# A change to a kernel

A Trainium2 kernel in raw Bass. Each change is traced through the code before it is run; then its result is given, and at the end why.

## The inputs

From the reference program:

~~~python
D_MODEL = 1024
BATCH = 1
SEQ = 256
DEPTH = 2
DEC_BATCH = 1
DEC_SEQ = 64
PAST_LEN = 512
CHUNK = 64
N_A_LAYERS = DEPTH // 2
N_B_LAYERS = DEPTH - N_A_LAYERS
N_DENSE = (DEPTH + 1) // 2
N_MOE = DEPTH // 2
GDN_HEADS = 8
GDN_DK = 128
GDN_DV = 128
GDN_QK_W = GDN_HEADS * GDN_DK
GDN_V_W = GDN_HEADS * GDN_DV
GDN_CONV_DIM = 2 * GDN_QK_W + GDN_V_W
GDN_IN_W = GDN_CONV_DIM + GDN_V_W + 2 * GDN_HEADS
CONV_W = 4
FOX_HEADS = 16
FOX_HEAD_DIM = D_MODEL // FOX_HEADS
FOX_W = FOX_HEADS * FOX_HEAD_DIM
KV_PROJ_W = 2 * FOX_W + FOX_HEADS
Q_BLOCK = 128
D_FF = 2816
N_EXPERTS = 8
TOP_K = 2
D_FF_EXPERT = 2816
NORM_EPS = 1e-6
kernel_name = "yoco_gdn_fox_stream_step"
~~~

The reference program's inputs, by name, type and shape:

~~~text
x_prompt: float32 [1, 256, 1024]
x_sample: float32 [1, 64, 1024]
c_prompt: float32 [1, 1024]
c_sample: float32 [1, 1024]
cache_k: float32 [1, 512, 16, 64]
cache_v: float32 [1, 512, 16, 64]
cache_logf: float32 [1, 512, 16]
state_delta: float32 [1, 1, 8, 128, 128]
state_conv: float32 [1, 1, 3, 3072]
ada_w: float32 [2, 1024, 6144]
ada_b: float32 [2, 6144]
pre_mix_g: float32 [2, 1024]
post_mix_g: float32 [2, 1024]
pre_ffn_g: float32 [2, 1024]
post_ffn_g: float32 [2, 1024]
gdn_w_in: float32 [1, 1024, 4112]
gdn_conv_w: float32 [1, 4, 3072]
gdn_a_log: float32 [1, 8]
gdn_dt_bias: float32 [1, 8]
gdn_o_gain: float32 [1, 128]
gdn_w_out: float32 [1, 1024, 1024]
kv_norm_g: float32 [1024]
kv_ada_w: float32 [1024, 2048]
kv_ada_b: float32 [2048]
kv_w: float32 [1024, 2064]
kv_b_f: float32 [16]
fox_w_q: float32 [1, 1024, 1024]
fox_w_o: float32 [1, 1024, 1024]
ffn_w_gate: float32 [1, 1024, 2816]
ffn_w_up: float32 [1, 1024, 2816]
ffn_w_down: float32 [1, 2816, 1024]
moe_router_w: float32 [1, 1024, 8]
moe_router_b: float32 [1, 8]
moe_w_gate: float32 [1, 8, 1024, 2816]
moe_w_up: float32 [1, 8, 1024, 2816]
moe_w_down: float32 [1, 8, 2816, 1024]
~~~

## The kernel

This version passes the check below. Parts that the changes do not touch are left out, as marked.

~~~python
import numpy as np
# ... lines 2 to 8 stand in the diff
U32 = mybir.dt.uint32
ACT = mybir.ActivationFunctionType
AX = mybir.AxisListType
P = 128
D = 1024
KT = D // P
TP, TS = 256, 64
T = TP + TS
STREAMS = ((0, TP), (TP, TS))
TOKEN_TILES = ((0, 128), (128, 128), (256, 64))
PAST = 512
H, DK = 8, 128
GC = 2 * H + H // 2
QKV_T = 3 * H
GDN_IN = 4 * D + 2 * H
CONV = 4
FH, FD = 16, 64
FF = 2816
FT = FF // P
# ... lines 28 to 32 left out
AHEAD = 2
# ... lines 34 to 40 left out
ADA_EARLY = 5
class Signal:
    def __init__(self, sem):
        self.sem, self.n = sem, 0
    def take(self, count):
        before = self.n
        self.n += count
        return before
class Serial:
    def __init__(self, sem):
        self.sem, self.n = sem, 0
# ... lines 52 to 68 left out
FF_CHUNK = 512
# ... lines 70 to 90 left out
def slab_list(i):
# ... lines 92 to 101 left out
    for f in range(FT):
# ... lines 103 to 124 left out
def ring_order(first, n_slabs):
    before = {first["ffn_up"] + AHEAD: ADA_EARLY, first["kv_w"] + AHEAD: ADA_EARLY + 1}
    order = []
    for n in range(n_slabs):
        if n in before:
            order += [("ada", ADA_GROUP * before[n] + j) for j in range(ADA_GROUP)]
        order.append(("w", n))
    return order
class Kernel:
    def __init__(self, nc, ctx, i, o):
# ... lines 135 to 158 left out
        self.ps = [ctx.enter_context(nc.psum_tensor(f"bank{b}", [P, 512], F32)) for b in range(8)]
        self.raw_full = [self.sem(f"raw_full{s}") for s in range(RAW)]
        self.raw_split = self.sem("raw_split")
        self.hi_ready = self.sem("hi_ready")
        self.split_read = self.sem("split_read")
        self.ada_full = [self.sem(f"ada_full{s}") for s in range(2 * SPL)]
        self.ada_read = self.sem("ada_read")
        self.ada_copied, self.ada_turned, self.ada_kept = self.sem("ada_copied"), self.sem("ada_turned"), self.sem("ada_kept")
# ... lines 167 to 169 left out
        self.sig = {n: Signal(self.sem(f"mix_{n}")) for n in ("scaled", "added", "squared", "summed", "part", "logs", "root", "coef",
                                                              "times", "by_act", "by_dve", "hi", "lo", "crossed", "grown", "old", "turned", "copied")}
# ... lines 172 to 181 left out
    def sb(self, name, shape, dt=F32):
        return self.ctx.enter_context(self.nc.sbuf_tensor(name, shape, dt))
    def sem(self, name):
        return self.ctx.enter_context(self.nc.semaphore(name))
    def split_buffers(self, stack, name):
        self.w_hi, self.w_lo = (stack.enter_context(self.nc.sbuf_tensor(f"{part}_{name}", [P, SPL, SLAB], F32R, side="right", align_bytes=128))
                                for part in ("w_hi", "w_lo"))
    def ada_buffers(self, stack, name):
        ring = stack.enter_context(self.nc.sbuf_tensor(f"ada_{name}", [P, 2 * SPL, SLAB], F32, side="right", align_bytes=128))
# ... lines 191 to 223 left out
    def split_hi(self, act, n):
# ... lines 225 to 228 left out
        act.activation(self.w_hi[:, n % SPL, 0:words], self.raw[:, self.slot(n), 0:words], ACT.Copy).then_inc(self.hi_ready, 1)
    def split_lo(self, dve, n):
        words = self.used(n)
        dve.wait_ge(self.raw_full[self.slot(n)], self.full_count(n))
        dve.wait_ge(self.hi_ready, n + 1)
# ... lines 234 to 245 left out
            sp.wait_ge(self.ada_read, n - 2 * SPL + 1)
        sp.dma_start(self.ada_ring[n % (2 * SPL)], self.ada_src[n]).then_inc(self.ada_full[n % (2 * SPL)], 16)
    def ada_tile(self, n):
        if ("ada", n) in self.place:
            return self.raw[:, self.place["ada", n] % RAW, :].rearrange("p (k n) -> p k n", n=512)
        return self.ada_ring[n % (2 * SPL)]
    def ada_arrived(self, pe, n):
        if ("ada", n) in self.place:
            p = self.place["ada", n]
            pe.wait_ge(self.raw_full[p % RAW], self.full_at(p))
# ... lines 256 to 262 stand in the diff
        self.ada_done = {"pe": 0, "act": 0, "dve": 0}
    def ada_unit(self, eng, count):
        for _ in range(min(count, self.ada_total - self.ada_done[eng])):
            g, j = divmod(self.ada_done[eng], ADA_GROUP + 1)
            self.ada_done[eng] += 1
            g += self.ada_first
            yield g, j, g * ADA_GROUP + j
            if j == ADA_GROUP and count < ADA_GROUP:
                return
    def ada_pe(self, pe, count=1):
# ... lines 273 to 303 left out
    def three(self, pe, out, w_hi, w_lo, x_hi, x_lo, start, stop):
        pe.matmul(out, w_hi, x_hi, start=start, stop=False)
        pe.matmul(out, w_hi, x_lo, start=False, stop=False)
        return pe.matmul(out, w_lo, x_hi, start=False, stop=stop)
# ... lines 308 to 310 left out
    def x_normed(self, kt, s):
        return self.ps[1 + kt // 2][:, kt % 2 * TP:kt % 2 * TP + TP] if s == 0 else self.ps[5][:, kt * TS:(kt + 1) * TS]
    def gain(self, name, layer=0):
# ... lines 314 to 318 left out
SH_M, SC_M, GT_M, SH_F, SC_F, GT_F = range(6)
KV_MOD = N_ADA
def setup_phase(k):
    nc, i = k.nc, k.i
    x_tok = k.y_tok
    with nc.sbuf_tensor("row_squares", [P, D], F32) as row_squares, \
            nc.sbuf_tensor("rows_a", [112, P], F32) as rows_a, \
            nc.sbuf_tensor("rows_b", [89, P], F32) as rows_b, \
            nc.sbuf_tensor("conv_rows", [7, QKV_T * P], F32) as conv_rows, \
            nc.sbuf_tensor("block_masks", [P, 6, P], F32) as masks, \
            nc.sbuf_tensor("x_squares", [P, 3], F32) as ss, nc.sbuf_tensor("x_diag", [P, 3, P], F32) as diag, \
            nc.semaphore("rows_in") as rows_in, nc.semaphore("first_in") as first_in, nc.semaphore("x_root") as root, nc.semaphore("x_diag_ready") as diag_ready, \
            nc.semaphore("small_in") as small_in, nc.semaphore("const_ready") as const_ready, \
            nc.semaphore("turned") as turned, nc.semaphore("copied") as copied, \
            nc.semaphore("c_cleared") as cleared, nc.semaphore("c_ready") as cond_ready, nc.Block() as block:
# ... lines 334 to 409 left out
        def _(pe):
            def turn(n):
# ... lines 412 to 414 left out
                for q, src in enumerate(ins):
                    last = pe.transpose(k.ps[6 + n % 2][:, q * width:(q + 1) * width], src, k.ident[0:src.shape[0], 0:src.shape[0]])
# ... lines 417 to 464 left out
        def _(dve):
# ... lines 466 to 474 left out
            def copy(n):
                ins, width, dst = turns[n]
                dve.wait_ge(turned, n + 1)
                src = k.ps[6 + n % 2][:, 0:len(ins) * width].rearrange("p (q n) -> p q n", n=width)
# ... lines 479 to 495 left out
class Renewal:
    def __init__(self, k, gain, scale, shift, halves=True, residual=True):
        self.k, self.gain, self.scale, self.shift, self.hi, self.lo = k, gain, scale, shift, None, None
        self.residual, self.rstd = residual, k.rstd
        self.k_coef = k.coef_next if residual else k.coef
        take = {n: s.take for n, s in k.sig.items()}
        self.coef0, self.times0 = take["coef"](1), take["times"](KT // 2)
        self.by_act0, self.by_dve0 = take["by_act"](len(BY_ACT)), take["by_dve"](KT - len(BY_ACT))
        if halves:
            self.hi0, self.lo0 = take["hi"](KT), take["lo"](KT)
    def into(self, hi, lo):
        self.hi, self.lo = hi, lo
        return self
# ... lines 509 to 511 left out
        sig = self.k.sig
# ... lines 513 to 517 left out
        k, sig = self.k, self.k.sig
# ... lines 519 to 524 left out
        k, sig = self.k, self.k.sig
# ... lines 526 to 533 left out
    def coefs(self, dve):
        k = self.k
        k.dve_chain.on(dve)(dve.tensor_scalar(self.k_coef[:], self.scale, 1.0, None, ALU.add))
        dve.tensor_tensor(self.k_coef[:], self.k_coef[:], self.gain.unsqueeze(2).to_broadcast([P, KT, 2]), ALU.mult).then_inc(k.sig["coef"].sem, 1)
# ... lines 538 to 548 left out
    def act(self, act):
        k, sig = self.k, self.k.sig
        act.wait_ge(sig["coef"].sem, self.coef0 + 1)
        def high(kt):
            if self.hi is None:
# ... lines 554 to 567 left out
    def dve(self, dve):
        k, sig = self.k, self.k.sig
        run = k.dve_chain.on(dve)
        def low(kt):
            if self.hi is not None:
# ... lines 573 to 598 left out
class Halves:
    def __init__(self, k, src, hi, lo):
        self.k, self.src, self.hi, self.lo = k, src, hi, lo
        self.hi0, self.lo0 = k.sig["hi"].take(KT), k.sig["lo"].take(KT)
    def ready(self, pe, kt):
        pe.wait_ge(self.k.sig["lo"].sem, self.lo0 + kt + 1)
    def act(self, act):
        for kt in range(KT):
            act.activation(self.hi[:, kt, :], self.src[:, kt, :], ACT.Copy).then_inc(self.k.sig["hi"].sem, 1)
    def dve(self, dve):
# ... lines 609 to 615 stand in the diff
    k.emptied_count += 2 * KT
    take = {n: sig[n].take for n in sig}
    coef0, root0 = take["coef"](1), take["root"](2)
    squared0 = take["squared"](KT)
    summed0, crossed0, grown0, old0 = take["summed"](KT - 2), take["crossed"](KT + 1), take["grown"](KT - 1), take["old"](2 * KT - 1)
# ... lines 621 to 628 stand in the diff
        def _(sp):
            if row_out is not None:
                sp.wait_ge(k.stores[0], k.n_store[0])
            last = k.at(n0 + n_slabs - 1)
            k.load_through(sp, last + (AHEAD if modulation else RAW))
            if row_out is not None:
                sp.wait_ge(sig["copied"].sem, copied0 + QKV_T // 4)
                for q in range(QKV_T // 4):
                    for s in range(2):
                        rows = slice(32 * (q % 4) + 3 * s, 32 * (q % 4) + 3 * s + 3)
                        k.store(sp, 0, k.o["conv"][s][0, 0][:, 512 * q:512 * q + 512], row_out[rows, q // 4, :])
            if modulation:
                k.load_through(sp, last + AHEAD + ADA_GROUP + 2)
            if row_out is not None:
                sp.wait_ge(k.stores[0], k.n_store[0])
        @block.tensor
        def _(pe):
# ... lines 646 to 651 stand in the diff
                pe.matmul(old_bank, k.ones[:], old_sum, start=True, stop=True)
            def modulate(count):
                if modulation:
                    k.ada_pe(pe, count)
            def begin_modulation(s, step):
# ... lines 657 to 663 stand in the diff
            pe.matmul(sum_bank, k.ones[:], y_sum, start=True, stop=False)
            pe.wait_ge(sig["squared"].sem, squared0 + KT)
            pe.matmul(sum_bank, k.ones[:], k.squares[:, (KT - 1) % 2, :], start=False, stop=True).then_inc(sig["part"].sem, 1)
            modulate(2 if row_out is None else 1)
            pe.wait_ge(sig["crossed"].sem, crossed0 + KT)
            pe.matmul(cross_bank, k.ones[:], cross_sum, start=True, stop=True)
            pe.wait_ge(sig["grown"].sem, grown0 + KT - 1)
            pe.matmul(grown_bank, k.ones[:], grown_sum, start=True, stop=True).then_inc(sig["part"].sem, 1)
            modulate(3)
# ... lines 673 to 679 stand in the diff
                    act.wait_ge(k.split_read, n0 + (t // 2 + 1) * len(n_k))
                if t >= 3:
                    act.wait_ge(sig["summed"].sem, summed0 + t - 2)
                if t == 0:
                    act.wait_ge(sig["old"].sem, old0 + 2 * KT - 1)
                act.activation(y_sum if t == 0 else k.squares[:, t % 2, :], bank[:, 0:T], ACT.Square).then_inc(sig["squared"].sem, 1)
                for s, (c0, n) in enumerate(STREAMS):
                    last = act.activation(k.yT[:, t, c0:c0 + n], bank[:, c0:c0 + n], ACT.Copy, scale=k.coef[:, t, s:s + 1])
                last.then_inc(emptied, 1)
                if t >= 3:
                    act.wait_ge(sig["grown"].sem, grown0 + t - 2)
                into = grown_sum if t == 0 else grown[t % 2]
                for s, (c0, n) in enumerate(STREAMS):
                    last = act.activation(into[:, c0:c0 + n], bank[:, c0:c0 + n], ACT.Square, scale=k.coef[:, t, s:s + 1])
# ... lines 694 to 699 left out
            for s in range(n_slabs):
                if s >= 1 and s % len(n_k) == 0:
                    stats(2 * (s // len(n_k)) - 2)
                    stats(2 * (s // len(n_k)) - 1)
# ... lines 704 to 707 left out
            act.wait_ge(sig["part"].sem, part0 + 2)
            run(act.activation(r_y, sum_bank, ACT.Ln, scale=1.0 / D, bias=k.eps[:]))
# ... lines 710 to 714 left out
        def _(dve):
# ... lines 716 to 734 left out
            renewal.coefs(dve)
            dve.tensor_tensor(k.coef[:], gate, gain.unsqueeze(2).to_broadcast([P, KT, 2]), ALU.mult).then_inc(sig["coef"].sem, 1)
            for s in range(n_slabs):
                if s >= 1 and s % len(n_k) == 0:
                    sum_up(2 * (s // len(n_k)) - 2)
                    sum_up(2 * (s // len(n_k)) - 1)
                k.ahead_lo(dve, n0 + s + AHEAD)
                if s == 0 and row_out is not None:
                    for q in range(QKV_T // 4):
                        rows = slice(32 * (q % 4), 32 * (q % 4) + 6)
                        dve.tensor_copy(row_out[rows, q // 4, :], k.ps[6 + q // 4][rows, :]).then_inc(sig["copied"].sem, 1)
# ... lines 746 to 753 left out
            dve.wait_ge(sig["part"].sem, part0 + 3)
            run(dve.tensor_tensor(cross, grown_bank, r_y, ALU.mult))
            run(dve.scalar_tensor_tensor(cross, cross_bank, 2.0, cross, ALU.mult, ALU.add))
            run(dve.tensor_tensor(cross, cross, r_y, ALU.mult))
            run(dve.tensor_tensor(cross, cross, old_bank, ALU.add))
            dve.tensor_scalar(cross, cross, 0.0, None, ALU.max).then_inc(sig["crossed"].sem, 1)
def dense_tiles(k, pe, n0, n_slabs, n_k, x_hi, x_lo, banks, bank_free, x_ready=None, turn=None, aside=None, half_done=None, last_slab=None):
    for s in range(n_slabs):
        group, g = divmod(s, len(n_k))
        m = n0 + s
        pe.wait_ge(k.raw_split, m + 1)
        w_hi = k.slab_view(k.w_hi, m % SPL, 0, 256, n_k[g], 256)
        w_lo = k.slab_view(k.w_lo, m % SPL, 0, 256, n_k[g], 256)
        if g == 0:
            bank_free(2 * group)
            bank_free(2 * group + 1)
        if last_slab is not None and s == n_slabs - 1:
            last_slab()
        steps = [(half, q) for half in range(2) for q in range(n_k[g])]
        if x_ready is not None and s == 0:
            steps = [(half, q) for q in range(n_k[g]) for half in range(2)]
        for half, q in steps:
            tile, kt, c = 2 * group + half, sum(n_k[:g]) + q, slice(half * P, (half + 1) * P)
            if x_ready is not None and s == half == 0:
                x_ready(kt)
            last = k.three(pe, banks[tile % len(banks)][:, 0:T], w_hi[:, q, c], w_lo[:, q, c], x_hi[:, kt, :],
                           x_lo[:, kt, :], start=(kt == 0), stop=(kt == sum(n_k) - 1))
            if half_done is not None and s == n_slabs - 1 and half == 0 and q == n_k[g] - 1:
                last.then_inc(half_done, 1)
            if aside is not None:
                aside(s, n_k[g] * half + q)
        last.then_inc(k.split_read, 1)
        if turn is not None and s < 3:
            turn(2 * s)
            turn(2 * s + 1)
def modulated(k, pe):
    def after(s, step):
        if s == 1 and step == 2 * KT - 1:
            k.ada_pe(pe, 1)
    return after
def conv_phase(k, h32, h_hi, h_lo, qkv, z_silu, last_rows, lnb, g):
    nc, n0, n_slabs = k.nc, k.first["w_in"], 16
# ... lines 796 to 799 left out
    with nc.sbuf_tensor("xp", [P, 4, T + 6], F32) as xp, nc.sbuf_tensor("conv_acc", [P, 2, T + 3], F32) as acc, \
            nc.semaphore("z_ready") as z_ready, \
            nc.semaphore("xp_ready") as xp_ready, nc.semaphore("xp_ctx") as xp_ctx, nc.semaphore("conv_done") as conv_done, \
            nc.semaphore("conv_step") as conv_step, nc.semaphore("silu_done") as silu_done, \
            nc.semaphore("rows_kept") as rows_kept, nc.sbuf_tensor("gate_a", [P, 2, GC], F32) as ta, \
            nc.semaphore("ba_done") as ba_done, nc.semaphore("a_ready") as a_ready, nc.semaphore("exp_ready") as exp_ready, \
            nc.Block() as block:
        psum = k.ps[7][:, 0:2 * GC].rearrange("p (two j) -> p two j", two=2)
# ... lines 808 to 810 left out
        def _(sp):
            for n in range(n0 + 3, n0 + n_slabs):
# ... lines 813 to 817 left out
        def _(pe):
            def bank_free(tile):
                if tile - 6 >= QKV_T:
                    pe.wait_ge(z_ready, tile - 5 - QKV_T)
                elif tile >= 6:
                    pe.wait_ge(xp_ready, tile - 5)
            def gate_products(s, step):
                if not GATES_AT <= s < GATES_AT + 2:
                    return
                n = 2 * KT * (s - GATES_AT) + step
# ... lines 828 to 840 left out
            dense_tiles(k, pe, n0, n_slabs, [KT], h_hi, h_lo, k.ps[0:6], bank_free,
# ... lines 842 to 845 left out
        def _(act):
# ... lines 847 to 850 left out
            def finish(s):
                act.wait_ge(k.split_read, n0 + s + 1)
                for t in (2 * s, 2 * s + 1):
                    bank = k.ps[t % 6]
                    if t < QKV_T:
# ... lines 856 to 859 left out
                        act.activation(xp[:, t % 4, TP + 6:T + 6], bank[:, TP:T], ACT.Copy).then_inc(xp_ready, 1)
                    else:
                        act.activation(z_silu[:, t - QKV_T, :], bank[:, 0:T], ACT.Silu).then_inc(z_ready, 1)
            for kt in range(KT):
                act.wait_ge(scaled, scaled0 + kt + 1)
                act.activation(h_hi[:, kt, :], h32[:, kt, :], ACT.Copy).then_inc(hi_done, 1)
# ... lines 866 to 868 left out
            for s in range(n_slabs):
# ... lines 870 to 876 left out
                if s == GATES_AT + 3:
                    chain = k.act_chain.on(act)
                    act.wait_ge(a_ready, 1)
# ... lines 880 to 886 left out
        def _(dve):
# ... lines 888 to 901 left out
            for kt in range(KT + 1):
# ... lines 903 to 907 left out
                if kt:
                    dve.wait_ge(hi_done, hi0 + kt)
                    dve.tensor_tensor(h_lo[:, kt - 1, :], h32[:, kt - 1, :], h_hi[:, kt - 1, :], ALU.subtract).then_inc(lo_done, 1)
            k.ahead_lo(dve, n0 + AHEAD - 1)
            for s in range(n_slabs):
# ... lines 913 to 917 left out
                if s == GATES_AT + 2:
                    dve.wait_ge(ba_done, 1)
                    run(dve.tensor_copy(lnb[:], psum[:, 0, :]))
                    dve.tensor_tensor(g[:], psum[:, 1, :], k.dt_bias[:], ALU.add).then_inc(a_ready, 1)
# ... lines 922 to 937 left out
def unit_phase(k, qkv):
    nc, pieces = k.nc, 2 * H * T // 512
    flat = qkv[:, 0:2 * H, :].rearrange("p t n -> p (t n)")
    sig = k.sig
# ... lines 942 to 945 left out
    with nc.sbuf_tensor("unit_sq", [P, 4, 512], F32) as sq, nc.sbuf_tensor("unit_inv", [P, pieces, 512], F32) as inv, \
# ... lines 947 to 952 left out
        def _(act):
            act.preload_act_table_set(LOG_EXP)
            for j in range(pieces):
                act.wait_ge(summed, summed0 + j + 1)
                act.activation(inv[:, j, :], k.ps[1 + j % 4][:], ACT.Ln, bias=k.eps[:]).then_inc(logs, 1)
# ... lines 958 to 962 left out
        def _(pe):
            for j in range(pieces):
# ... lines 965 to 967 left out
                pe.matmul(k.ps[1 + j % 4][:], k.ones[:], sq[:, j % 4, :], start=True, stop=True).then_inc(summed, 1)
# ... lines 969 to 982 left out
def delta_phase(k, qkv, lnb, g, oT, z_silu, hi, lo, last_rows):
# ... lines 984 to 988 left out
    with ExitStack() as mem:
        def sb(name, shape):
            return mem.enter_context(nc.sbuf_tensor(name, shape, F32))
        def sem(name):
            return mem.enter_context(nc.semaphore(name))
# ... lines 994 to 1017 left out
        sig = k.sig
# ... lines 1019 to 1027 left out
        block = mem.enter_context(nc.Block())
        b = k.ps
        U = (0, 1, 2)
        S = 2
# ... lines 1032 to 1037 left out
        sum_bank = (b[2], b[3], b[4], b[3], b[4])
# ... lines 1039 to 1047 left out
        both = (lower, upper)
# ... lines 1049 to 1057 left out
        def by64(bank, nh=H):
# ... lines 1059 to 1088 left out
        def _(pe):
# ... lines 1090 to 1147 left out
            def product(j):
# ... lines 1149 to 1156 left out
                bank = by64(p_bank(j))
# ... lines 1158 to 1177 left out
            def off(c):
                pe.wait_ge(xy_ready, item(LEVELS, c) + 1)
                bank = by64((b[7], b[2])[c])
# ... lines 1181 to 1183 left out
            def join(c):
                pe.wait_ge(join_ready, c + 1)
                pe.wait_ge(w_ready, len(steps))
                bank = by64((b[1], b[7])[c])
# ... lines 1188 to 1266 left out
            def norm_sum(n):
# ... lines 1268 to 1271 left out
                pe.matmul(sum_bank[n][:], k.ones[:], sq[n], start=True, stop=True).then_inc(summed, 1)
# ... lines 1273 to 1278 left out
            for half in range(2):
                for h in range(4 * half, 4 * half + 4):
                    bank = by128((b[1], b[7])[half])
# ... lines 1282 to 1293 left out
        def _(dve):
# ... lines 1295 to 1408 left out
            def gate(n):
# ... lines 1410 to 1462 left out
        def _(act):
            def exps(u):
# ... lines 1465 to 1468 left out
                e, banks = et_of(u), (b[1], b[2])
# ... lines 1470 to 1476 left out
                if u < S:
                    for half in range(2):
                        last = act.activation(eg[:, 512 * half:512 * half + 512], banks[half][:], ACT.Exp)
# ... lines 1480 to 1492 left out
            def rows_out(u, banks):
                for half in range(heads_of[u] // 4):
                    last = act.activation(v_tok[u][:, 4 * half:4 * half + 4, :], by128(banks[half]), ACT.Copy)
# ... lines 1496 to 1539 left out
            def invert(n):
                act.wait_ge(summed, summed0 + n + 1)
                act.activation(inverse[n], sum_bank[n][:], ACT.Ln, scale=1.0 / DK, bias=k.eps[:]).then_inc(logs, 1)
# ... lines 1543 to 1547 left out
            act.wait_ge(k.ada_read, ADA_EARLY * ADA_GROUP)
# ... lines 1549 to 1567 left out
def copy_phase(k, n0, n_slabs, n_k, x_hi, x_lo, dst, scale=1.0, renewal=None, rows=None, caches=None, modulation=False):
    nc = k.nc
    groups = n_slabs // len(n_k)
    emptied, emptied0 = k.emptied, k.emptied_count
    k.emptied_count += 2 * groups
    with nc.Block() as block:
        @block.sync
        def _(sp):
            if caches is not None:
                caches.sp(sp)
            if rows is not None:
                rows.far_bias.load(sp, 0, 2, rows.far_bias.first)
            k.load_through(sp, k.at(n0 + n_slabs - 1) + RAW)
            if rows is not None:
                rows.sp(sp)
        @block.tensor
        def _(pe):
            def bank_free(tile):
                if tile >= 6:
                    pe.wait_ge(emptied, emptied0 + tile - 5)
            dense_tiles(k, pe, n0, n_slabs, n_k, x_hi, x_lo, k.ps[0:6], bank_free,
                        None if renewal is None else lambda kt: renewal.ready(pe, kt),
                        None if rows is None else lambda n: rows.pe(pe, n),
                        modulated(k, pe) if modulation else None)
        @block.scalar
        def _(act):
            def finish(group):
                act.wait_ge(k.split_read, n0 + (group + 1) * len(n_k))
                for t in (2 * group, 2 * group + 1):
                    act.activation(dst[:, t, :], k.ps[t % 6][:, 0:T], ACT.Copy, scale=scale).then_inc(emptied, 1)
            if renewal is not None:
                renewal.act(act)
            k.ahead_hi(act, n0 + AHEAD - 1)
            for s in range(n_slabs):
                if s >= 1 and s % len(n_k) == 0:
                    finish(s // len(n_k) - 1)
                k.ahead_hi(act, n0 + s + AHEAD)
                if s == 0 and modulation:
# ... lines 1606 to 1608 left out
        def _(pool):
            if caches is not None:
                renewal.ready(pool, KT - 1)
                caches.pool(pool)
        @block.vector
        def _(dve):
            if renewal is not None:
                renewal.dve(dve)
            for s in range(n_slabs):
                k.ahead_lo(dve, n0 + s + AHEAD)
                if s == 2 and modulation:
                    k.ada_dve(dve, ADA_GROUP + 1)
# ... lines 1621 to 1631 stand in the diff
            k.load_through(sp, k.at(n0 + n_slabs - 1) + RAW)
        @block.tensor
        def _(pe):
            def bank_free(tile):
                if tile >= 6:
                    pe.wait_ge(a_ready, (tile - 6) // 2 + 1)
            dense_tiles(k, pe, n0, n_slabs, [KT], h_hi, h_lo, k.ps[0:6], bank_free, lambda kt: renewal.ready(pe, kt),
                        aside=modulated(k, pe))
        @block.scalar
        def _(act):
            def silu(f):
                act.wait_ge(k.split_read, n0 + f + 1)
                if f >= 2:
                    act.wait_ge(a_ready, f - 1)
                act.activation(gs[:, f % 2, :], k.ps[2 * f % 6][:, 0:T], ACT.Silu).then_inc(gate_ready, 1)
            def high(f):
                act.wait_ge(a_ready, f + 1)
                act.activation(a_hi[:, f, :], a32[f % 2], ACT.Copy).then_inc(hi_ready, 1)
            renewal.act(act)
            k.ahead_hi(act, n0 + AHEAD - 1)
            for s in range(n_slabs):
# ... lines 1653 to 1659 left out
            silu(n_slabs - 1)
            high(n_slabs - 1)
        @block.vector
        def _(dve):
            def product(f):
                dve.wait_ge(gate_ready, f + 1)
                if f >= 2:
                    dve.wait_ge(lo_ready, f - 1)
                dve.tensor_tensor(a32[f % 2], k.ps[(2 * f + 1) % 6][:, 0:T], gs[:, f % 2, :],
                                  ALU.mult).then_inc(a_ready, 1)
            def low(f):
                dve.wait_ge(hi_ready, f + 1)
                dve.tensor_tensor(a_lo[:, f, :], a32[f % 2], a_hi[:, f, :], ALU.subtract).then_inc(lo_ready, 1)
            renewal.dve(dve)
            k.ahead_lo(dve, n0 + AHEAD - 1)
            for s in range(n_slabs):
# ... lines 1676 to 1682 left out
            product(n_slabs - 1)
            low(n_slabs - 1)
def value_phase(k, h_hi, h_lo, h32, v_new, logf, past_logf, neg_rows, neg_far, past_k, k_past_t, caches_in, query):
    nc, n0, n_slabs = k.nc, k.first["kv_w2"], 4
    emptied, emptied0 = k.emptied, k.emptied_count
    k.emptied_count += n_slabs
    with nc.sbuf_tensor("lf_t", [P, 3, FH], F32) as lt, \
            nc.semaphore("lf_done") as lf_done, nc.semaphore("lf_pre") as pre, nc.semaphore("lf_ln") as ln_ready, \
            nc.semaphore("lf_ready") as ready, nc.semaphore("sums_done") as sums_done, nc.semaphore("sums_kept") as sums_kept, \
            nc.Block() as block:
# ... lines 1693 to 1695 left out
        logits = k.ps[6][:, 0:3 * FH].rearrange("p (t h) -> p t h", h=FH)
        own_sums, past_sums = k.ps[6][:, 0:T], k.ps[7]
        prompt_wide = [(wide[:, 4, :], P), (wide[:, 5, :], P)]
        sample_wide = [(wide[:, t, :], P) for t in range(PAST // P)] + [(wide[0:TS, 6, :], TS)]
        def turn_bank(n):
            return k.ps[7 - n % 2]
        @block.sync
        def _(sp):
            k.load_through(sp, k.at(n0 + n_slabs - 1) + RAW)
# ... lines 1705 to 1710 left out
        def _(pe):
# ... lines 1712 to 1718 left out
            def sums(n):
# ... lines 1720 to 1724 left out
                elif n < 6:
                    rows(past_sums[:, (n - 2) * P:(n - 1) * P], sample_wide, n - 2)
                elif n == 6:
                    rows(own_sums[:, TP:T], sample_wide, 4).then_inc(sums_done, 1)
            def turn(n):
                if n == 0:
                    pe.wait_ge(caches_in, 32)
                elif n == 1:
                    pe.wait_ge(pre, 1)
                elif n == 4:
# ... lines 1735 to 1742 left out
            for s in range(n_slabs):
# ... lines 1744 to 1749 left out
                for t, (t0, nt) in enumerate(TOKEN_TILES):
                    for kt in range(KT):
                        x_hi, x_lo = h_hi[:, kt, t0:t0 + nt], h_lo[:, kt, t0:t0 + nt]
                        last = k.three(pe, k.ps[3 * (s % 2) + t][0:nt, 0:256], x_hi, x_lo, w_hi[:, kt, :], w_lo[:, kt, :],
# ... lines 1754 to 1756 left out
                        step = t * KT + kt
# ... lines 1758 to 1762 left out
                        elif s == 2 and step % 3 == 2:
                            sums(step // 3)
                        elif s % 2 and step % 6 == 5:
                            turn(4 * (s // 2) + step // 6)
        @block.scalar
        def _(act):
            run = k.act_chain.on(act)
            def finish(s):
                act.wait_ge(k.split_read, n0 + s + 1)
                for t, (t0, nt) in enumerate(TOKEN_TILES):
                    last = act.activation(v_new[0:nt, t, s * 256:(s + 1) * 256], k.ps[3 * (s % 2) + t][0:nt, 0:256], ACT.Copy)
                last.then_inc(emptied, 1)
            k.ahead_hi(act, n0 + AHEAD - 1)
            for s in range(n_slabs):
# ... lines 1777 to 1786 left out
            finish(n_slabs - 1)
# ... lines 1788 to 1823 left out
class FarBias:
    def __init__(self, space, far, first, rest):
        self.space = space.rearrange("p t (h n) -> p (t h) n", n=PAST)
        self.far = far.rearrange("(p two) n -> two p n", two=2)
        self.first, self.rest = first, rest
# ... lines 1829 to 1834 left out
        for part, rs in enumerate((slice(0, FD), slice(FD, P))):
# ... lines 1836 to 1842 left out
class KeyRows:
    def __init__(self, k, k_new, k_rows, v_new, far_bias):
        self.k, self.k_new, self.k_rows, self.v_new, self.far_bias = k, k_new, k_rows, v_new, far_bias
        self.turned, self.copied = k.sig["turned"].sem, k.sig["copied"].sem
        self.turned0, self.copied0 = k.sig["turned"].take(6), k.sig["copied"].take(6)
# ... lines 1848 to 1855 left out
    def dve(self, dve, n):
# ... lines 1857 to 1859 left out
        dve.tensor_copy(self.k_rows[0:nt, t, half * 512:(half + 1) * 512], self.k.ps[6 + n % 2][0:nt, :]).then_inc(self.copied, 1)
# ... lines 1861 to 1871 left out
def attention_phase(k, qT, k_new, k_past, v_new, v_past, caches_in, neg_rows, far_bias, mask, o_hi, o_lo, slots, cleared_in):
    nc = k.nc
    with ExitStack() as mem:
        def sb(name, shape):
            return mem.enter_context(nc.sbuf_tensor(name, shape, F32))
        def sem(name):
            return mem.enter_context(nc.semaphore(name))
# ... lines 1879 to 1886 left out
        block = mem.enter_context(nc.Block())
# ... lines 1888 to 2039 left out
class Caches:
    def __init__(self, k, past_k, past_logf, mask, v_new, caches_in):
        self.k, self.past_k, self.past_logf, self.mask, self.v_new, self.caches_in = k, past_k, past_logf, mask, v_new, caches_in
# ... lines 2043 to 2057 left out
def moe_phase(k, mem, renewal, h32, h_tok, row, w, idx_f, idx, rounds, slots, scattered_in, y_in, final, gates_ready):
    nc, i = k.nc, k.i
    n0 = k.first["moe"]
    def sb(name, shape, dt=F32):
        return mem.enter_context(nc.sbuf_tensor(name, shape, dt))
    hg_hi, hg_lo = sb("hg_hi", [P, KT, 2 * P], F32R), sb("hg_lo", [P, KT, 2 * P], F32R)
    a_hi, a_lo = sb("act_hi", [P, FT, P], F32R), sb("act_lo", [P, FT, P], F32R)
    gs, a32 = sb("e_silu", [P, FF_CHUNK]), sb("e_act", [P, 2, FF_CHUNK])
# ... lines 2066 to 2071 left out
    with ExitStack() as sems:
        def sem(name):
            return sems.enter_context(nc.semaphore(name))
# ... lines 2075 to 2088 left out
        side_turned, side_turned0 = k.sig["part"].sem, k.sig["part"].take(1)
# ... lines 2090 to 2094 left out
        block = sems.enter_context(nc.Block())
# ... lines 2096 to 2099 left out
        both = ((slice(0, 2), P), (slice(2, 3), TS))
# ... lines 2101 to 2103 left out
        gate = xg
        G, TB, DB, Y = k.ps[0:2], k.ps[2:4], k.ps[4:6], k.ps[6:8]
# ... lines 2106 to 2182 left out
        def _(sp):
            def bring_gates(r):
                sp.wait_ge(x_turned, r * (2 * NE) + 2 * NE)
                for s in range(2):
                    sp.dma_start(gate[:, s, :], gate_far[s].partition_broadcast(P)).then_inc(gates_in, 16)
# ... lines 2188 to 2206 left out
        def _(pe):
# ... lines 2208 to 2279 left out
            def run_round(r):
# ... lines 2281 to 2288 left out
                for e in range(NE):
# ... lines 2290 to 2292 left out
                    for j in range(UP_SLABS):
                        c, name, k0, kts, _, n = UP[j]
                        bank = G[name == "moe_w_up"]
# ... lines 2296 to 2326 left out
                for t, (t0, nt) in enumerate(TOKEN_TILES):
                    for n in range(2):
                        c = slice(512 * n, 512 * n + 512)
                        bank = (G, TB, Y)[t][n][0:nt, :]
# ... lines 2331 to 2334 left out
                        pe.matmul(bank, last_t[:, t0:t0 + nt], out[:, LAST % 2, c], start=(t < 2), stop=True).then_inc(told, 1)
# ... lines 2336 to 2338 left out
        def _(act):
            def high(m):
# ... lines 2341 to 2343 left out
                act.activation(h_tok[0:nt, t, half * 512:(half + 1) * 512], k.ps[KEPT[m]][0:nt, :], ACT.Copy).then_inc(tok_kept, 1)
            def x_row(m):
# ... lines 2346 to 2348 left out
                act.activation(k.x_tok[0:nt, t, half * 512:(half + 1) * 512], k.ps[KEPT[m]][0:nt, :], ACT.Copy).then_inc(tok_kept, 1)
# ... lines 2350 to 2360 left out
            def split(r, g):
# ... lines 2362 to 2364 left out
                act.activation(k.w_hi[:, m % SPL, :], k.raw[:, k.slot(m), :], ACT.Copy).then_inc(k.hi_ready, 1)
            def silu(r, e, c, j):
# ... lines 2367 to 2370 left out
                act.activation(gs[:, 0:n], G[0][:, 0:n], ACT.Silu).then_inc(silu_done, 1)
# ... lines 2372 to 2432 left out
        def _(dve):
# ... lines 2434 to 2496 left out
            def split(r, g):
                m = n0 + g
                dve.wait_ge(k.raw_full[k.slot(m)], full_count(r, g))
                dve.wait_ge(k.hi_ready, r * ROUND_SLABS + (m + 1))
# ... lines 2501 to 2512 left out
            def product(r, e, c, j):
# ... lines 2514 to 2518 left out
                dve.tensor_tensor(a32[:, c % 2, 0:n], G[1][:, 0:n], gs[:, 0:n], ALU.mult).then_inc(a_done, 1)
# ... lines 2520 to 2537 left out
            def run_round(r):
# ... lines 2539 to 2557 left out
                if first_round(r):
                    run(dve.memset(final.sums, 0.0))
# ... lines 2560 to 2568 left out
                run(dve.memset(final.sums, 0.0))
            n_rounds = run_round(0)
            more_rounds(dve, n_rounds, run_round)
            final.dve(dve, gate, (G, TB, Y))
# ... lines 2573 to 2575 left out
class Final:
    def __init__(self, k, done):
        self.k, self.done = k, done
        self.sums = k.wlf[:, 1, 0:4]
        self.scaled0, self.whole0, self.root0 = (k.sig[n].take(c) for n, c in (("scaled", 3), ("added", 3), ("root", 3)))
        self.told, self.told0 = k.sig["squared"].sem, k.sig["squared"].take(6)
        self.summed, self.summed0 = k.sig["summed"].sem, k.sig["summed"].take(2)
        self.squared, self.squared0 = k.sig["logs"].sem, k.sig["logs"].take(1)
        self.gated, self.gated0 = k.sig["times"].sem, k.sig["times"].take(3)
        self.junk = k.raw[:, 0:2, :].rearrange("p a n -> p (a n)")[:, 0:3 * D].rearrange("p (t n) -> p t n", t=3)
        self.rows = k.raw[:, 2:4, :].rearrange("p a n -> p (a n)")[:, 0:3 * D].rearrange("p (t n) -> p t n", t=3)
    def act(self, act):
        k, sums, root = self.k, self.sums, self.k.sig["root"].sem
        run = k.act_chain.on(act)
        def inverse(t):
            nt = TOKEN_TILES[t][1]
            run(act.activation(sums[0:nt, t:t + 1], sums[0:nt, t:t + 1], ACT.Ln, scale=1.0 / D, bias=k.eps[0:nt]))
            act.activation(sums[0:nt, t:t + 1], sums[0:nt, t:t + 1], ACT.Exp, scale=-0.5).then_inc(root, 1)
        for t in range(2):
            act.wait_ge(self.summed, self.summed0 + t + 1)
            run(act.activation(self.junk[:, t, :], k.y_tok[:, t, :], ACT.Square, accum_out=sums[:, t:t + 1]))
# ... lines 2597 to 2599 left out
        for n in range(2):
            last = act.activation(self.junk[0:nt, 2, n * 512:(n + 1) * 512], k.ps[6 + n][0:nt, :], ACT.Square, accum_out=sums[0:nt, 2 + n:3 + n])
        last.then_inc(self.squared, 1)
        act.wait_ge(self.squared, self.squared0 + 1)
        run(act.activation(sums[0:nt, 2:3], sums[0:nt, 3:4], ACT.Identity, bias=sums[0:nt, 2:3]))
        inverse(2)
    def dve(self, dve, gate, banks):
        k, sums, rows = self.k, self.sums, self.rows
        def whole(t):
            for n in range(2):
                c = slice(n * 512, (n + 1) * 512)
                dve.wait_ge(self.told, self.told0 + 2 * t + n + 1)
                last = dve.tensor_tensor(k.y_tok[:, t, c], k.y_tok[:, t, c], banks[t][n][:], ALU.add)
            last.then_inc(self.summed, 1)
        def gated(t):
            dve.wait_ge(self.summed, self.summed0 + t + 1)
            dve.tensor_tensor(rows[:, t, :], k.y_tok[:, t, :], gate[:, 0, :], ALU.mult).then_inc(self.gated, 1)
        def row(t):
# ... lines 2618 to 2620 left out
            dve.scalar_tensor_tensor(rows[0:nt, t, :], rows[0:nt, t, :], sums[0:nt, t:t + 1], k.x_tok[0:nt, t, :], ALU.mult,
                                     ALU.add).then_inc(self.done, 1)
# ... lines 2623 to 2630 left out
        for n in range(2):
            c = slice(n * 512, (n + 1) * 512)
            last = dve.tensor_tensor(rows[0:nt, 2, c], banks[2][n][0:nt, :], gate[0:nt, 1, c], ALU.mult)
        last.then_inc(self.gated, 1)
        row(2)
    def sp(self, sp):
        k = self.k
        for t, (t0, nt) in enumerate(TOKEN_TILES):
            sp.wait_ge(self.done, t + 1)
            k.store(sp, 0, k.o["y"][t // 2][0, t * P % TP:t * P % TP + nt, :], self.rows[0:nt, t, :])
        sp.wait_ge(k.stores[0], k.n_store[0])
def build(nc, i, o):
    ctx = ExitStack()
    with ctx:
        k = Kernel(nc, ctx, i, o)
        squares = ctx.enter_context(ExitStack())
        k.squares = squares.enter_context(nc.sbuf_tensor("squares", [P, 3, T], F32))
        k.c_pad = ctx.enter_context(nc.sbuf_tensor("c_pad", [P, KT, 32 + C_AT], F32))
        k.ada_rows = k.squares[:].rearrange("p a n -> p (a n)")[:, 0:512]
        early = ctx.enter_context(ExitStack())
        k.wba = early.enter_context(nc.sbuf_tensor("wba", [P, KT, 2 * H], F32))
        k.a_log = early.enter_context(nc.sbuf_tensor("a_log", [P, GC], F32))
        k.dt_bias = early.enter_context(nc.sbuf_tensor("dt_bias", [P, GC], F32))
        k.masks = early.enter_context(nc.sbuf_tensor("masks", [P, 6, TS], F32))
        k.tri_half = early.enter_context(nc.sbuf_tensor("tri_half", [P, TS], F32))
        k.neg_mask = early.enter_context(nc.sbuf_tensor("neg_mask", [P, TS], F32))
        k.conv_cols = early.enter_context(nc.sbuf_tensor("conv_cols", [P, QKV_T, 7], F32))
        split = ctx.enter_context(ExitStack())
        k.split_buffers(split, "in")
        right = ctx.enter_context(ExitStack())
# ... lines 2661 to 2664 left out
        def parts(stack, name, tiles=KT):
            return tuple(stack.enter_context(nc.sbuf_tensor(f"{name}_{part}", [P, tiles, T], F32R)) for part in ("hi", "lo"))
        with ExitStack() as gdn:
            def sb(name, shape, dt=F32):
                return gdn.enter_context(nc.sbuf_tensor(name, shape, dt))
            with nc.sbuf_tensor("z_silu", [P, H, T], F32) as z_silu:
# ... lines 2671 to 2673 left out
            with nc.sbuf_tensor("qkv", [P, QKV_T, T], F32) as qkv:
# ... lines 2675 to 2678 left out
            with nc.sbuf_tensor("lnb", [P, GC], F32) as lnb, nc.sbuf_tensor("g", [P, GC], F32) as g:
                with ExitStack() as s:
                    h32 = k.yT
                    h_hi, h_lo = parts(s, "h_mix0")
                    conv_phase(k, h32, h_hi, h_lo, qkv, z_silu, last_rows, lnb, g)
                split.close()
                ring = gdn.enter_context(ExitStack())
                k.ada_buffers(ring, "delta")
                k.ada_units(range(1, ADA_EARLY))
                unit_phase(k, qkv)
                ring.close()
                split = ctx.enter_context(ExitStack())
                k.split_buffers(split, "main")
                k.split_limit = k.first["w_o"]
                delta_phase(k, qkv, lnb, g, k.yT, z_silu, o_hi, o_lo, last_rows)
            row_out = sb("row_out", [P, 2, 512])
            k.ada_units([ADA_EARLY])
            to_ffn = Renewal(k, k.gain("pre_ffn", 0), k.mod_tiles(0, SC_F), k.mod_tiles(0, SH_F))
            mixed_phase(k, k.first["w_out"], 4, [KT], o_hi, o_lo, k.mod_tiles(0, GT_M), k.gain("post_mix", 0),
                        sb("mix_sums", [P, 6, T]), to_ffn, row_out, modulation=True)
# ... lines 2699 to 2711 stand in the diff
                return s.enter_context(nc.sbuf_tensor(name, shape, dt))
            h_hi, h_lo = parts(s, "h_one")
            cleared_in = s.enter_context(nc.semaphore("cleared_in"))
            k_new, v_new, past_k = sb("k_new", [P, KT, T]), sb("v_new", [P, 3, D]), sb("past_k", [P, PAST // P, D])
            k_past = sb("k_past_t", [P, KT, PAST])
            neg_rows, neg_far = sb("neg_rows", [P, TP + KEYS_S]), nc.dram_tensor("neg_rows_far", (FH, PAST), F32).ap()
            mask = k.mask
            past_logf, logf = sb("past_logf", [P, PAST // P, FH]), sb("logf", [P, 3, FH])
            caches_in = s.enter_context(nc.semaphore("caches_in"))
            copy_phase(k, k.first["kv_w"], 4, [KT], h_hi, h_lo, k_new, renewal=to_kv.into(h_hi, h_lo),
                       caches=Caches(k, past_k, past_logf, mask, v_new, caches_in), modulation=True)
            value_phase(k, h_hi, h_lo, k.yT, v_new, logf, past_logf, neg_rows, neg_far, past_k, k_past, caches_in,
                        Renewal(k, k.gain("pre_mix", 1), k.mod_tiles(1, SC_M), k.mod_tiles(1, SH_M), False, False))
            far_bias = FarBias(past_k[:], neg_far, caches_in, cleared_in)
            copy_phase(k, k.first["w_q"], 4, [KT], h_hi, h_lo, k.yT, scale=FD ** -0.5, renewal=Halves(k, k.yT, h_hi, h_lo),
                       rows=KeyRows(k, k_new, past_k[:, 0:3, :], v_new, far_bias))
            split.close()
            with ExitStack() as s2:
                v_past = s2.enter_context(nc.sbuf_tensor("v_past", [P, PAST // P, D], F32))
                attention_phase(k, k.yT, k_new, k_past, v_new, v_past, caches_in, neg_rows, far_bias, mask, h_hi, h_lo, slots, cleared_in)
            k.split_buffers(ctx, "late")
            k.split_limit = k.first["moe"] + AHEAD
            to_router = Renewal(k, k.gain("pre_ffn", 1), k.mod_tiles(1, SC_F), k.mod_tiles(1, SH_F), False)
            mixed_phase(k, k.first["w_o"], 4, [KT], h_hi, h_lo, k.mod_tiles(1, GT_M), k.gain("post_mix", 1), k_past[:, 0:6, :], to_router)
        with ExitStack() as s:
            def sb(name, shape, dt=F32):
                return s.enter_context(nc.sbuf_tensor(name, shape, dt))
# ... lines 2739 to 2741 left out
            scattered_in, y_in = s.enter_context(nc.semaphore("scattered_in")), [s.enter_context(nc.semaphore(f"y_in{t}")) for t in range(3)]
            k.x_tok, k.y_tok = k.y_tok, k.x_tok
            moe_phase(k, s, to_router, k.yT, h_tok, row, w, idx_f, idx, rounds, slots, scattered_in, y_in,
                         Final(k, s.enter_context(nc.semaphore("y_done"))), s.enter_context(nc.semaphore("gates_ready")))
def kernel(**inputs):
    import concourse.bacc as bacc
    from concourse.bass_utils import run_bass_kernel_spmd
# ... lines 2749 to 2754 left out
~~~

## The check

Each version is built for the chip and then run in the instruction-level simulator with its race detector on. The run must end, and the outputs must be finite and agree with the reference within bounds. A version can fail by a data race, a semaphore race, a deadlock, NaN or inf, wrong values, a read of memory that it has not written, or a refusal by the build. The simulator fills memory that was never written with NaN and refuses most reads of bytes that still belong to an earlier tile.

## Change 1, to the kernel above

~~~diff
--- before.py
+++ after.py
@@ -2,7 +2,7 @@
 import concourse.bass as bass
 import concourse.mybir as mybir
 from concourse.alu_op_type import AluOpType as ALU
-from contextlib import ExitStack
+from contextlib import ExitStack, nullcontext
 F32 = mybir.dt.float32
 F32R = mybir.dt.float32r
 I32 = mybir.dt.int32
@@ -256,7 +256,7 @@
         else:
             pe.wait_ge(self.ada_full[n % (2 * SPL)], 16 * (n // (2 * SPL) + 1))
     def ada_banks(self, g):
-        return (self.ps[0], self.ps[0]) if g < ADA_EARLY else (self.ps[4], self.ps[7])
+        return (self.ps[0], self.ps[0]) if g < ADA_EARLY else (self.ps[4 if g == ADA_EARLY else 0], self.ps[7])
     def ada_units(self, groups):
         self.ada_first = groups[0]
         self.ada_total = len(groups) * (ADA_GROUP + 1)
@@ -609,7 +609,7 @@
         for kt in range(KT):
             dve.wait_ge(self.k.sig["hi"].sem, self.hi0 + kt + 1)
             dve.tensor_tensor(self.lo[:, kt, :], self.src[:, kt, :], self.hi[:, kt, :], ALU.subtract).then_inc(self.k.sig["lo"].sem, 1)
-def mixed_phase(k, n0, n_slabs, n_k, x_hi, x_lo, gate, gain, sums, renewal, row_out=None, modulation=False):
+def mixed_phase(k, n0, n_slabs, n_k, x_hi, x_lo, gate, gain, sums, renewal, row_out=None, modulation=False, shared=None, before=None):
     nc, sig = k.nc, k.sig
     groups = n_slabs // len(n_k)
     emptied, emptied0 = k.emptied, k.emptied_count
@@ -621,8 +621,9 @@
     part0 = take["part"](3)
     copied0 = take["copied"](QKV_T // 4) if row_out is not None else 0
     y_sum, r_y = k.squares[:, 2, :], k.squares[:, 2, :]
-    sum_bank, cross_bank, grown_bank, old_bank = (k.ps[b][:, 0:T] for b in (7, 6, 2, 3))
-    with nc.Block() as block:
+    banks = k.ps[0:6] if before is None else k.ps[2:6] + k.ps[0:2]
+    sum_bank, cross_bank, grown_bank, old_bank = (b[:, 0:T] for b in (k.ps[7], k.ps[6], banks[2], banks[3]))
+    with nc.Block() if shared is None else nullcontext(shared) as block:
         cross_sum, grown_sum, old_sum, cross = (sums[:, n, 0:T] for n in range(4))
         grown = (sums[:, 4, 0:T], sums[:, 5, 0:T])
         @block.sync
@@ -646,6 +647,8 @@
             def bank_free(tile):
                 if tile >= 6:
                     pe.wait_ge(emptied, emptied0 + 2 * (tile - 5))
+                elif before is not None and tile % 2 == 0:
+                    before.bank_free(pe, tile)
             def old_sums():
                 pe.wait_ge(sig["old"].sem, old0 + 2 * KT - 1)
                 pe.wait_ge(emptied, emptied0 + 2 * 4)
@@ -657,7 +660,11 @@
                 if s == n_slabs - 1 and step == n_k[-1] - 1:
                     pe.wait_ge(emptied, emptied0 + 2 * 5)
                     modulate(2)
-            dense_tiles(k, pe, n0, n_slabs, n_k, x_hi, x_lo, k.ps[0:6], bank_free, half_done=sig["part"].sem, last_slab=old_sums,
+                if before is not None and s == 1 and step == 2 * n_k[1] - 1:
+                    before.all_inputs(pe)
+            if before is not None:
+                before.first_inputs(pe)
+            dense_tiles(k, pe, n0, n_slabs, n_k, x_hi, x_lo, banks, bank_free, half_done=sig["part"].sem, last_slab=old_sums,
                         aside=begin_modulation if modulation else None)
             modulate(1 if row_out is None else 2)
             pe.wait_ge(sig["summed"].sem, summed0 + KT - 2)
@@ -673,7 +680,7 @@
         @block.scalar
         def _(act):
             def stats(t):
-                bank = k.ps[t % 6]
+                bank = banks[t % 6]
                 if t == KT - 2:
                     act.wait_ge(sig["part"].sem, part0 + 1)
                 else:
@@ -1621,11 +1628,20 @@
                 if rows is not None and s < 3:
                     rows.dve(dve, 2 * s)
                     rows.dve(dve, 2 * s + 1)
-def ffn_up_phase(k, h_hi, h_lo, a_hi, a_lo, renewal):
+class FfnSignals:
+    def __init__(self, stack, nc):
+        self.gate_ready, self.a_ready, self.a_hi_ready, self.a_lo_ready = (
+            stack.enter_context(nc.semaphore(n)) for n in ("gate_ready", "a_ready", "a_hi_ready", "a_lo_ready"))
+    def bank_free(self, pe, tile):
+        pe.wait_ge(self.a_ready, FT - 2 + tile // 2)
+    def first_inputs(self, pe):
+        pe.wait_ge(self.a_lo_ready, 2 * KT)
+    def all_inputs(self, pe):
+        pe.wait_ge(self.a_lo_ready, FT)
+def ffn_up_phase(k, block, done, h_hi, h_lo, a_hi, a_lo, renewal):
     nc, n0, n_slabs = k.nc, k.first["ffn_up"], FT
-    with nc.sbuf_tensor("gate_silu", [P, 2, T], F32) as gs, \
-            nc.semaphore("gate_ready") as gate_ready, nc.semaphore("a_ready") as a_ready, \
-            nc.semaphore("a_hi_ready") as hi_ready, nc.semaphore("a_lo_ready") as lo_ready, nc.Block() as block:
+    gate_ready, a_ready, hi_ready, lo_ready = done.gate_ready, done.a_ready, done.a_hi_ready, done.a_lo_ready
+    with nc.sbuf_tensor("gate_silu", [P, 2, T], F32) as gs:
         a32 = (k.rstd, k.y_flat[:, KT * T:KT * T + T])
         @block.sync
         def _(sp):
@@ -2699,13 +2715,15 @@
         early.close()
         with ExitStack() as s:
             a_hi, a_lo = parts(s, "ffn_act", FT)
+            done = FfnSignals(s, nc)
+            block = s.enter_context(nc.Block())
             with ExitStack() as s2:
                 h_hi, h_lo = parts(s2, "h_ffn0")
-                ffn_up_phase(k, h_hi, h_lo, a_hi, a_lo, to_ffn.into(h_hi, h_lo))
+                ffn_up_phase(k, block, done, h_hi, h_lo, a_hi, a_lo, to_ffn.into(h_hi, h_lo))
             k.ada_units([ADA_EARLY + 1])
             to_kv = Renewal(k, k.gain("kv"), k.mod[:, KV_MOD + KT:KV_MOD + 2 * KT, :], k.mod[:, KV_MOD:KV_MOD + KT, :])
             mixed_phase(k, k.first["ffn_down"], 12, [8, 8, 6], a_hi, a_lo, k.mod_tiles(0, GT_F), k.gain("post_ffn", 0),
-                        s.enter_context(nc.sbuf_tensor("ffn_sums", [P, 6, T], F32)), to_kv, modulation=True)
+                        s.enter_context(nc.sbuf_tensor("ffn_sums", [P, 6, T], F32)), to_kv, modulation=True, shared=block, before=done)
         slots = nc.dram_tensor("slot_rows_far", (NE * SLOTS, D), F32).ap()
         with ExitStack() as s:
             def sb(name, shape, dt=F32):
~~~

### Trace

1. Hunks in order.
- Import of `nullcontext`.
- `ada_banks`: group 5 keeps `(ps[4], ps[7])`; group 6 becomes `(ps[0], ps[7])`, formerly `(ps[4], ps[7])`.
- `mixed_phase` gains `shared` and `before`. With `before`, the tile banks become `ps[2:6] + ps[0:2]`, `grown_bank` is `banks[2]` = ps[4], `old_bank` is `banks[3]` = ps[5], and the block may be reused.
- `bank_free`: even tiles below 6 call `before.bank_free`.
- `begin_modulation` adds `all_inputs`; `first_inputs` precedes `dense_tiles`, which takes `banks`.
- `stats` reads `banks[t % 6]`.
- `FfnSignals` holds the four FFN semaphores; `ffn_up_phase` takes a block.
- `build`: one block covers `ffn_up` and `ffn_down`, and `ffn_sums` is allocated inside it.

2. Bank handover from `ffn_up` to `ffn_down`, now without a block end between them. FT is 22, so the up tiles are 0..43 on bank tile%6. Slab 19 holds tiles 38, 39 in ps[2], ps[3]; slab 20 holds 40, 41 in ps[4], ps[5]; slab 21 holds 42, 43 in ps[0], ps[1].
Down tile 0 (ps[2]) waits `a_ready >= FT - 2 + 0` = 20, which is product(19). Tile 2 (ps[4]) waits 21, product(20). Tile 4 (ps[0]) waits 22, product(21). Each product first waits `gate_ready >= f + 1`, so the Silu read of the even bank is also over. Odd tiles follow their even partner in the same group. Tiles 6 and 7 reuse ps[2] and ps[3] under `emptied`. The rotation is right.

3. Inputs of `ffn_down`. `first_inputs` waits `a_lo_ready >= 16`. Slab 0 uses kt 0..7 and slab 1 uses 8..15. `aside` runs at s=1, step 8+7=15, which equals 2*8-1, and `all_inputs` waits 22 before slab 2 reads kt 16..21. `aside` is not None because `modulation=True`. low(f) waits `hi_ready >= f + 1`, so both halves are covered.
Could this deadlock? product(21) and low(21) depend on up slabs that PE issued earlier, and silu(21), high(21) stand before the down work on ACT. The printed lines show no wait back on PE's down work.

4. `ffn_sums` against freed memory. It takes 6*320*4 = 7680 bytes per partition and may lie over `h_ffn0` (10240 bytes per half) or `gate_silu`, both released while the block is open. Is there a write before PE has read h? DVE has passed product(21), behind `gate_ready` 22, behind ACT's `split_read` for slab 21, which is PE's last h read. ACT writes `grown_sum` in `stats`, after a `split_read` of `ffn_down` or `part`. The `gs` reads are DVE's own products, and ACT's first `sums` write stands behind its own silu(21) and high(21), which waited for `split_read` of slab 21 and `a_ready` 22. Both engines are held back. The lines that build `old_sum` are left out; its place in the DVE function is inferred.

5. Special banks in the down tail. `old_sums` waits `emptied0 + 8`, two counts per tile, so tiles 0..3 are emptied, and ps[5] was tile 3. `grown_bank` ps[4] was tile 2. ps[7] and ps[6] are not in the tile set. Modulation products of group 6 begin at s=11, step 5, after `emptied0 + 10`: tiles 0..4 are emptied, and tile 4 was in ps[0]. So ps[0] is free when group 6 starts to accumulate there, and ps[4] would have collided with `grown_bank`. Inside this phase the new choice fits.

6. How long does group 6 live in ps[0]? A group has `ADA_GROUP + 1` units per engine. PE's calls in this `mixed_phase` (`row_out` is None) are modulate(2), then `modulate(1 ...)`, then `modulate(2 ...)`, then `modulate(3)`: 8 units. The value of ADA_GROUP is left out. Seven groups (5 early and two more) hold 12*8+16 = 112 column tiles of modulation, 28 blocks of 512 columns. A raw slab viewed `"p (k n)"` with n=512 and 2048 words carries 4 of the 8 K tiles, so there are 56 slabs, 8 per group. On that count PE's j=0..7 run in `ffn_down` and the ninth unit, j=8, runs in the next phase, at `modulated`: `if s == 1 and step == 2 * KT - 1: k.ada_pe(pe, 1)`.

7. Who evacuates the product bank? The names `ada_copied`, `ada_turned`, `ada_kept` and `k.ada_rows` (a view of `k.squares`) give a chain: copy the rows out of PSUM, transpose on PE, keep. In `copy_phase` ACT has `if s == 0 and modulation:` with its body left out, and DVE has `if s == 2 and modulation: k.ada_dve(dve, ADA_GROUP + 1)`. DVE's nine units all fall in `copy_phase`, and ACT's step there sits at s=0. The ACT part of `mixed_phase` shows no modulation call in its printed lines, and its squares buffer is still in use to the end (`r_y`, `k.squares[:, t % 2, :]`). So the rows of group 6 leave ps[0] during the kv_w `copy_phase`.

8. What does PE do to ps[0] there? `copy_phase` passes `k.ps[0:6]`, and its `bank_free` waits only `if tile >= 6`. At s=0, kt=0, tile 0 issues `three(...)` into `banks[0][:, 0:T]` with `start=True`. It waits for `raw_split` and `renewal.ready(pe, 0)`, neither of which speaks of the modulation copy. ACT in the same block runs `renewal.act(act)`, `ahead_hi`, then at s=0 the modulation step that reads ps[0]. The PE write of columns 0..319 and the ACT read of the product bank are two engines in one bank with nothing between them. PE does not wait for the copy until its unit at s=1, step 15, after tiles 0 and 1 are finished.

9. Was the old bank exposed the same way? With ps[4], the first kv tile there is tile 4, at s=2, after PE's unit at s=1, which needs the copied rows. That ordered PE's overwrite behind ACT's copy. For group 5 the bank is still ps[4], and `ffn_up` reaches tile 4 at s=2 likewise. Only group 6 loses the order. The block end between `ffn_down` and `copy_phase` separates the phases, but the copy stands on the later side.

10. Effect. The Trainium skill's PSUM page states that two engines in one bank and quadrant at once collide, with reads returning wrong data, and asks for a semaphore guard by bank. Here PE overwrites the sums, so the modulation of group 6 could also become finite but wrong. The race detector would see the unordered pair before any comparison of outputs.

11. Weighing. The handover of steps 2 to 4 looks sound. The fault lies in the moved modulation bank: group 6 in ps[0] should outlive `ffn_down`, and kv_w tile 0 overwrites ps[0] with no wait. The remaining doubt is the left-out ACT body, which could hold the copy elsewhere. The forecast is a data race on PSUM bank 0, with wrong values as the consequence behind it.

Verdict before the run: it fails with a data race (chance of passing: 20 in 100).

### Result

The version failed with a data race.

~~~text
PsumBankConflict: PSUM bank conflict (core 0): Activation READ(bank0) and the earlier PE WRITE(bank0) both use PSUM bank 0, partitions 0-31, and nothing orders them: the earlier instruction is PE instruction #3883 and engine Activation is only synchronized with PE instructions through #3862.
Prior Instruction I-7004 :  PE Matmult out=[dt.float32@bank0_set:[[512, 128], [1, 320]]] in=[dt.float32r@h_one_hi_set+960:[[2560, 128], [1, 320]], dt.float32r@w_lo_main_set+768:[[6144, 128], [1, 128]]] start_tensor_calc=False stop_tensor_calc=False tile_size=(128, 128) tile_position=(0, 0) 
Current Instruction I-7234 : ACT Activation wait:S[ada_read]>=56 out=[dt.float32@squares_set:[[960, 128], [1, 512]]] in=[dt.float32@bank0_set:[[512, 128], [1, 512]], 0, 1, 0] func=ActivationFunctionType.Copy  update:S[ada_copied]++1
~~~

## Trying a fix

Step 8 of the trace found this fault. The `PE Matmult` on `h_one_hi_set+960` is kt 3 of kv_w tile 0 in `bank0`. The unordered reader is ACT's 512-column copy into `squares_set`, behind `ada_read` 56, seven groups of eight. Group 6 needs ps[4] again, so `grown_bank` must leave it.

~~~diff
--- before.py
+++ after.py
@@ -257,5 +257,5 @@
             pe.wait_ge(self.ada_full[n % (2 * SPL)], 16 * (n // (2 * SPL) + 1))
     def ada_banks(self, g):
-        return (self.ps[0], self.ps[0]) if g < ADA_EARLY else (self.ps[4 if g == ADA_EARLY else 0], self.ps[7])
+        return (self.ps[0], self.ps[0]) if g < ADA_EARLY else (self.ps[4], self.ps[7])
     def ada_units(self, groups):
         self.ada_first = groups[0]
@@ -623,5 +623,5 @@
     y_sum, r_y = k.squares[:, 2, :], k.squares[:, 2, :]
     banks = k.ps[0:6] if before is None else k.ps[2:6] + k.ps[0:2]
-    sum_bank, cross_bank, grown_bank, old_bank = (b[:, 0:T] for b in (k.ps[7], k.ps[6], banks[2], banks[3]))
+    sum_bank, cross_bank, grown_bank, old_bank = (b[:, 0:T] for b in (k.ps[7], k.ps[6], banks[2 if before is None else 4], banks[3]))
     with nc.Block() if shared is None else nullcontext(shared) as block:
         cross_sum, grown_sum, old_sum, cross = (sums[:, n, 0:T] for n in range(4))
~~~

Group 6 starts in ps[4] after `emptied0 + 10`, when tile 2 is long emptied, and kv_w reaches ps[4] only at tile 4, behind the PE unit of slab 1. `grown_bank` becomes ps[0], the bank of tile 4, written after `grown0 + KT - 1`; tiles 6 and 7 use ps[2] and ps[3]. The block end covers its last read. The remaining risk is a later fault in left-out lines that the first one hid. Chance of passing: 87 in 100.

The patched version passed the check.

The run confirms that ps[4] for group 6 and ps[0] for `grown_bank` leave no unordered pair in the simulator; the patched version was not run on a chip. The patch cures the fault. It gives up only the move of group 6's bank and keeps the shared block and the rotation. The two hunks were tested together. Another place is a wait in `copy_phase` before tile 0, with more order. That PE's unit of slab 1 waits for the copy rests on left-out lines.

## Why change 1 failed

The rule is from the Trainium skill's PSUM page and the check's message: two engines on one bank and quadrant must be ordered. Before the change, kv_w's first write to group 6's bank came after PE's unit at s=1, step 15; that unit's wait is not printed, but is likely what protected the copy. A chip could be harmed: the page gives wrong data for colliding reads, and a `start=True` product overwrites the sums if it lands before the copy. Not run on a chip.

The trace in hindsight. The forecast was right, and step 8 decided it. Step 6's count of 8 per group used a slab width whose definition is left out; the message's semaphore count fits it. Steps 7 and 9 rested on the left-out ACT body and `ada_pe`; the message settles that the copy runs against kv_w tile 0, while the wait in PE's ninth unit stays unprinted. Step 4's placement of `ffn_sums` and step 2's rotation stand unchanged in the patched version, which passed in the simulator. Step 5's remark that ps[4] would have met `grown_bank` is why the patched version moves that bank too; no run tested ps[4] without that move.

To carry over. When a PSUM bank that stays live across a phase end is reassigned, find the next phase's first accesses to the new bank and the wait or block end that puts them behind the last use of what it holds, and do not check only the phase being edited.
